# A change to a kernel

A Trainium2 kernel in Tile. Each change is traced through the code before it is run; then its result is given, and at the end why.

## The inputs

From the reference program:

~~~python
D_MODEL = 1024
BATCH = 1
SEQ = 512
DEPTH = 2
GRID_W = 64
CTX_LEN = 256
MIX_WIDTH = D_MODEL
RET_WIDTH = MIX_WIDTH // 2
POOL_WIDTH = MIX_WIDTH - RET_WIDTH
RET_HEADS = 4
RET_HEAD_DIM = RET_WIDTH // RET_HEADS
RET_CHUNK = 128
POOL_WINDOWS = (2, 4, 8, 16)
POOL_GROUPS = len(POOL_WINDOWS)
POOL_GROUP_DIM = POOL_WIDTH // POOL_GROUPS
IN_PROJ_WIDTH = 4 * RET_WIDTH + POOL_WIDTH
IN_PROJ_SPLITS = (RET_WIDTH, 2 * RET_WIDTH, 3 * RET_WIDTH, 4 * RET_WIDTH)
N_GROUPS = 4
EXPERTS_PER_GROUP = 8
N_EXPERTS = N_GROUPS * EXPERTS_PER_GROUP
TOP_K = 2
EXPERT_FF = D_MODEL // 2
MOE_BLOCK = 128
ROPE_BASE = 10000.0
NORM_EPS = 1e-6
kernel_name = "hybrid_retention_pool_hmoe_dit"
_drawn_inputs = setup_inputs
def setup_inputs(seed: int = 0) -> dict:
    key = jax.random.key(seed)
    ks = jax.random.split(key, 24)
    f32 = jnp.float32
    def nrm(k, shape, scale):
        return jax.random.normal(k, shape, f32) * scale
    gamma0 = 1.0 - 2.0 ** (-5.0 - np.arange(RET_HEADS, dtype=np.float32))
    logit0 = jnp.asarray(np.log(gamma0 / (1.0 - gamma0)), f32)
    return {
        "x": nrm(ks[0], (BATCH, SEQ, D_MODEL), 1.0),
        "c": nrm(ks[1], (BATCH, D_MODEL), 1.0),
        "ctx": nrm(ks[2], (BATCH, CTX_LEN, D_MODEL), 1.0),
        "c_ctx": nrm(ks[3], (D_MODEL,), 1.0),
        "ada_w": nrm(ks[4], (DEPTH, D_MODEL, 6 * D_MODEL), 0.5 * D_MODEL ** -0.5),
        "ada_b": nrm(ks[5], (DEPTH, 6 * D_MODEL), 0.02),
        "norm1_g": 1.0 + nrm(ks[6], (DEPTH, D_MODEL), 0.1),
        "w_in": nrm(ks[7], (DEPTH, D_MODEL, IN_PROJ_WIDTH), D_MODEL ** -0.5),
        "decay_fwd": logit0[None, :] + nrm(ks[8], (DEPTH, RET_HEADS), 0.05),
        "decay_bwd": logit0[None, :] + nrm(ks[9], (DEPTH, RET_HEADS), 0.05),
        "pool_w": nrm(ks[10], (DEPTH, POOL_GROUPS, POOL_GROUP_DIM, POOL_GROUP_DIM), POOL_GROUP_DIM ** -0.5),
        "pool_scale": 1.0 + nrm(ks[11], (DEPTH, POOL_WIDTH), 0.1),
        "w_out": nrm(ks[12], (DEPTH, MIX_WIDTH, D_MODEL), MIX_WIDTH ** -0.5),
        "norm2_g": 1.0 + nrm(ks[13], (DEPTH, D_MODEL), 0.1),
        "router_g_w": nrm(ks[14], (DEPTH, D_MODEL, N_GROUPS), D_MODEL ** -0.5),
        "router_g_b": nrm(ks[15], (DEPTH, N_GROUPS), 0.01),
        "router_e_w": nrm(ks[16], (DEPTH, D_MODEL, N_EXPERTS), D_MODEL ** -0.5),
        "router_e_b": nrm(ks[17], (DEPTH, N_EXPERTS), 0.01),
        "exp_w_gate": nrm(ks[18], (DEPTH, N_EXPERTS, D_MODEL, EXPERT_FF), D_MODEL ** -0.5),
        "exp_w_up": nrm(ks[19], (DEPTH, N_EXPERTS, D_MODEL, EXPERT_FF), D_MODEL ** -0.5),
        "exp_w_down": nrm(ks[20], (DEPTH, N_EXPERTS, EXPERT_FF, D_MODEL), EXPERT_FF ** -0.5),
        "final_norm_g": 1.0 + nrm(ks[21], (D_MODEL,), 0.1),
    }
def setup_inputs(seed=0):
    import zlib
    import numpy as np
    out = dict(_drawn_inputs(seed))
    spreads = {}
    factors = {'router_g_b': 32.017, 'router_e_b': 6.64}
    for name, (base, spread) in spreads.items():
        noise = np.random.default_rng([zlib.crc32(name.encode()), seed]).standard_normal(out[name].shape)
        drawn = base * np.exp(spread * noise) if base else spread * noise
        out[name] = __import__('jax').numpy.asarray(drawn.astype(out[name].dtype))
    for name, factor in factors.items():
        out[name] = (out[name] * factor).astype(out[name].dtype)
    return out
~~~

## The kernel

This version passes the check below. Parts that the changes do not touch are left out, as marked.

~~~python
import math
from contextlib import ExitStack
import concourse.bass as bass
import concourse.tile as tile
from concourse import mybir
from concourse._compat import with_exitstack
F32 = mybir.dt.float32
F16 = mybir.dt.float16
BF16 = mybir.dt.bfloat16
I32 = mybir.dt.int32
U32 = mybir.dt.uint32
AF = mybir.ActivationFunctionType
# ... lines 13 to 15 left out
D = 1024
NLAT = 512
NCTX = 256
DEPTH = 2
H = 4
KC = 8
NE = 32
FF = 512
CAP = 96
WS = 64.0
IWS = 1.0 / WS
VS = 1024.0
EPS = 1e-6
KSC = 128.0 ** -0.5
WINS = (2, 4, 8, 16)
# ... lines 31 to 37 stand in the diff
@with_exitstack
def kernel_body(ctx: ExitStack, tc: tile.TileContext, a: dict, out: bass.AP):
    nc = tc.nc
    pc = ctx.enter_context(tc.tile_pool(name="const", bufs=1))
    pg = ctx.enter_context(tc.tile_pool(name="g", bufs=NG))
    prw = ctx.enter_context(tc.tile_pool(name="r", bufs=NR))
    pw = ctx.enter_context(tc.tile_pool(name="w", bufs=10))
    ps_ = ctx.enter_context(tc.tile_pool(name="s", bufs=6))
    pp = ctx.enter_context(tc.tile_pool(name="p", bufs=8, space=bass.MemoryType.PSUM))
    pd = ctx.enter_context(tc.tile_pool(name="d", bufs=1, space=bass.MemoryType.DRAM))
    ctx.enter_context(tc.manual_schedule())
    def G(shape, dt, name):
        return pg.tile(shape, dt, name=name, tag="G")
    def R(shape, dt, name):
        return prw.tile(shape, dt, name=name, tag="R")
    def W(shape, dt, name="wt"):
        return pw.tile(shape, dt, name=name, tag="W")
    def S(shape, dt=F32, name="st"):
        return ps_.tile(shape, dt, name=name, tag="S")
    def P(shape, name="pt"):
        return pp.tile(shape, F32, name=name, tag="P")
    V, A, Q, T = nc.vector, nc.scalar, nc.gpsimd, nc.tensor
    modr = [pd.tile([4, 2, D], F32, name=f"modr{l}") for l in range(DEPTH)]
    xs = [pd.tile([6 * 128, D], F32, name=f"xs{l}") for l in range(DEPTH)]
# ... lines 62 to 66 left out
    def mod_item(l, sec, q):
        return ("mod", l, sec, q), a["ada_w"][l, :, sec * D:(sec + 1) * D].rearrange(
            "(p c) f -> p c f", c=KC)[:, 2 * q:2 * q + 2, :], [128, 2, D]
    def win_item(l, g, hf):
        return ("win", l, g, hf), a["w_in"][l, g, hf * 512:(hf + 1) * 512, :].rearrange(
# ... lines 72 to 85 left out
    ada_plan = [[[] for _ in range(20)]]
    for n in ADA_PE:
        ada_plan[0][n].append(pk.pop(0))
    for n in ADA_DVE:
        ada_plan[0][n].append(mk.pop(0))
    assert not pk and not mk
    mk = [(1, s, q) for s in range(2, 6) for q in range(4)]
    ada_plan.append([[mod_item(*mk[n - 4])] if n > 3 else [] for n in range(20)])
    for l in range(DEPTH):
        if l:
            items += [win_item(l, g, hf) for g in (4, 0) for hf in range(2)]
        else:
            for n in (0, 1, "w0", 2, 3, "w1", 4, 5, 6, 7):
                items.append(win_item(0, 4, int(n[1])) if isinstance(n, str) else ada_item(0, 0, n))
        for n in range(20):
            mi, sub = divmod(n, 4)
            if sub < 2 and l <= mi < 4:
                items.append(win_item(l, MATS[mi + 1], sub))
            if mi == 4 and sub >= 2:
                items.append(wout_item(l, 0, sub - 2))
            items += ada_plan[l][n]
        items += [wout_item(l, 1, 0), wout_item(l, 1, 1)]
        ex = [exp_item(l, e, m, hf) for e in range(NE) for m in range(3) for hf in range(2)]
        items += ex[:2]
        items += ex[2:]
    st = {"nl": 0, "ng": 0, "depth": 4}
    raws = {}
    def pump():
        while st["nl"] < len(items) and st["nl"] - st["ng"] < st["depth"]:
            key, src, shape = items[st["nl"]]
# ... lines 116 to 118 left out
            st["nl"] += 1
    def get(*key):
        assert items[st["ng"]][0] == key, (items[st["ng"]][0], key)
        if key not in raws:
            st["depth"] = max(st["depth"], 1)
            pump()
        t = raws.pop(key)
        st["ng"] += 1
        return t
    cf = pc.tile([128, a["cf"].shape[1]], F32, name="cf")
    cvt = pc.tile([128, 80], F32, name="cv")
# ... lines 130 to 132 left out
    sel = pc.tile([128, KC, 32], F32, name="sel")
# ... lines 134 to 138 left out
    xt = []
    for j in range(2):
        t = G([128, 2, D], F32, "x")
        nc.sync.dma_start(out=t, in_=x_src[j * 256:(j + 1) * 256, :].rearrange("(t p) d -> p t d", p=128))
        xt.append(t)
    nc.sync.dma_start(out=cf[:, 0:CF0], in_=a["cf"][:, 0:CF0])
    st["depth"] = 5
# ... lines 146 to 152 left out
    ident = cslice(128)
# ... lines 154 to 165 left out
    par = pc.tile([128, a["par"].shape[1]], F32, name="par")
    rw = par[:, 0:2 * KC * 36].rearrange("p (l c n) -> p l c n", l=2, c=KC)
    rb = par[:, 576:576 + 72].rearrange("p (l n) -> p l n", l=2)
    psc = par[:, 648:656].rearrange("p (l g) -> p l g", l=2)
    V.memset(sel, 0.0)
    A.activation(sel[:, :, 0:2], cv, AF.Silu)
    ones_c = pc.tile([128, 1], F32, name="ones_c")
    V.memset(ones_c, 1.0 / 128.0)
    mhalf = pc.tile([128, 8], F32, name="mhalf")
    V.memset(mhalf, -0.5)
    ones32 = pc.tile([128, 32], F32, name="ones32")
    V.memset(ones32, 1.0)
# ... lines 178 to 183 stand in the diff
    dneg = pc.tile([128, 128], F32, name="dneg")
    lg = pc.tile([128, 16], F32, name="lg")
    nlg = pc.tile([128, 16], F32, name="nlg")
    lg128 = pc.tile([128, 16], F32, name="lg128")
    cdec = pc.tile([128, 16], F32, name="cdec")
    kdec = pc.tile([128, 16], F32, name="kdec")
    def decay_tables():
        lgx = pc.tile([128, 4, 16], F32, name="lgx")
        u, z, z2, acc = (lgx[:, i, :] for i in range(4))
        V.tensor_scalar(u, dec, -1.0, None, op0=ALU.mult)
        V.tensor_tensor(u, u, dec, op=ALU.max)
        A.activation(u, u, AF.Exp, scale=-1.0)
        V.tensor_scalar(z, u, 2.0, None, op0=ALU.add)
        V.reciprocal(z, z)
        V.tensor_tensor(z, z, u, op=ALU.mult)
        V.tensor_tensor(z2, z, z, op=ALU.mult)
# ... lines 200 to 205 left out
        V.tensor_tensor(acc, acc, z, op=ALU.mult)
        V.tensor_scalar(lg, dec, 0.0, None, op0=ALU.min)
        V.scalar_tensor_tensor(lg, acc, -2.0, lg, op0=ALU.mult, op1=ALU.add)
        V.tensor_scalar(nlg, lg, -1.0, None, op0=ALU.mult)
        V.tensor_scalar(lg128, lg, 128.0, None, op0=ALU.mult)
        A.activation(cdec, lg128, AF.Exp)
        for j in range(4):
            V.tensor_scalar(kdec[:, 4 * j:4 * j + 4], lg[:, 4 * j:4 * j + 4], pcol[:, j % 2:j % 2 + 1], None, op0=ALU.mult)
        A.activation(kdec, kdec, AF.Exp)
    abT = [pc.tile([128, 16, 2], F32, name=f"abT{l}") for l in range(DEPTH)]
    adaps = {}
    ada_late = []
    def ada_chunk(l, s, c):
        first, last = (c % 2 == 0, c % 2 == 1) if s == 0 else (c == 0, c == KC - 1)
        if first:
            adaps[l, s] = P([128, 512], "adap")
        pt = adaps[l, s]
        raw = get("ada", l, s, c)
        for j in range(4):
# ... lines 225 to 228 left out
            T.matmul(pt[32 * j:32 * j + 32, :], lhsT=lhs, rhs=rhs, start=first, stop=last)
# ... lines 230 to 233 left out
        bt = W([128, 512], F32, "adab")
        if s == 0:
            V.tensor_copy(bt, pt)
            ada_late.append((l, c // 2, bt))
            return
        nc.sync.dma_start(out=bt, in_=a["adab1"])
        V.tensor_tensor(bt, pt, bt, op=ALU.add)
# ... lines 241 to 245 left out
    def mod_chunk(l, sec, q):
        nv = 2 if l == 0 or sec < 2 else 1
        raw = get("mod", l, sec, q)
        if q == 0:
            accs[l, sec] = R([128, nv, D], F32, "acc")
        if q == 2 and sec >= 2:
            bt = W([128, 512], F32, "adab")
            nc.sync.dma_start(out=bt[0:64 * nv], in_=a["adab"][l, sec - 2, 0:64 * nv])
            gt = None
            if sec == 4:
                gt = W([128, 512], F32, "adag")
# ... lines 257 to 267 left out
        if q == 3:
            mod_done.append((l, sec, nv))
    mod_done = []
    def mod_sums(keep=0):
        while len(mod_done) > keep:
            l, sec, nv = mod_done.pop(0)
            acc = accs.pop((l, sec))
            if sec < 2:
                pt = P([128, KC, 2], "abp")
                for m in range(KC):
                    for v in range(2):
                        T.matmul(pt[:, m, v:v + 1], lhsT=acc[:, v, m * 128:(m + 1) * 128], rhs=ones32[:, 0:1],
                                 start=True, stop=True)
                o = abT[l].rearrange("p (s m) v -> p s m v", s=2)[:, sec]
                V.tensor_tensor(o, pt, adac[:, l, sec].unsqueeze(2).to_broadcast([128, KC, 2]), op=ALU.add)
                if sec:
                    V.scalar_tensor_tensor(o, o, 1.0, adac[:, l, 2].unsqueeze(2).to_broadcast([128, KC, 2]),
# ... lines 285 to 287 left out
            bt, gt = adabg.pop((l, sec))
            pt = P([128, 512], "adap")
            for j in range(2 * nv):
                T.matmul(pt[32 * j:32 * j + 32, :], lhsT=ones32, rhs=acc[:, j // 2, (j % 2) * 512:(j % 2 + 1) * 512],
                         start=True, stop=True)
            V.tensor_tensor(bt[0:np_], pt[0:np_], bt[0:np_], op=ALU.add)
# ... lines 294 to 297 left out
            for j in range(2 * nv):
                nc.sync.dma_start(out=modr[l][sec - 2, j // 2, (j % 2) * 512:(j % 2 + 1) * 512].unsqueeze(0),
                                  in_=bt[32 * j:32 * j + 1, :])
    def ada_columns():
        while ada_late:
            l, q, bt = ada_late.pop(0)
            tp = P([128, 2, 2, 2], "abp")
            for m in range(4):
                T.matmul(tp[:, m // 2, m % 2, :], lhsT=bt[:, m * 128:(m + 1) * 128], rhs=colsel, start=True, stop=True)
            o = abT[l].rearrange("p (s q m) v -> p s q m v", s=2, q=4)[:, :, q]
            ad = adac[:, l].rearrange("p k (q m) -> p k q m", q=4)
            for sec in range(2):
                V.tensor_tensor(o[:, sec], tp[:, sec], ad[:, sec, q].unsqueeze(2).to_broadcast([128, 2, 2]), op=ALU.add)
            V.scalar_tensor_tensor(o[:, 1], o[:, 1], 1.0, ad[:, 2, q].unsqueeze(2).to_broadcast([128, 2, 2]),
                                   op0=ALU.add, op1=ALU.mult)
    def mod_rows(l, sec, nv=2, tmp_=True):
        t = (R if tmp_ else G)([128, nv, D], F32, "modrow")
        nc.scalar.dma_start(out=t, in_=modr[l][sec, 0:nv].unsqueeze(0).to_broadcast([128, nv, D]))
        return t
    rwa = pc.tile([128, 2, KC, 36], F32, name="rwa")
    rba = pc.tile([128, 2, 36], F32, name="rba")
    def rms(xin, eng=None):
        sq = W([128, D], BF16, "sqj")
        ss = S([128, 1], F32, "ss")
        A.activation(sq, xin, AF.Square, accum_out=ss)
        (eng or V).tensor_scalar(ss, ss, 1.0 / D, EPS, op0=ALU.mult, op1=ALU.add)
        Q.tensor_tensor(ss, ss, mhalf[:, 0:1], op=ALU.pow)
        return ss
    def conv_half(t, hi, lo):
        A.activation(hi, t, AF.Copy, scale=WS)
        V.scalar_tensor_tensor(lo, t, WS, hi, op0=ALU.mult, op1=ALU.subtract)
    convs = {}
    def conv_w(kind, l, g, hf):
        if hf == 0:
            convs[kind, l, g] = (G([128, KC, 512], F16, "whi"), G([128, KC, 512], F16, "wlo"))
        hi, lo = convs[kind, l, g]
        t = get(kind, l, g, hf)
        conv_half(t, hi[:, 4 * hf:4 * hf + 4, :], lo[:, 4 * hf:4 * hf + 4, :])
        pump()
    def mm3(o, lh, ll, rh, rl, first, last):
        T.matmul(o, lhsT=lh, rhs=rh, start=first, stop=False)
        T.matmul(o, lhsT=lh, rhs=rl, start=False, stop=False)
        T.matmul(o, lhsT=ll, rhs=rh, start=False, stop=last)
    def split(hi, lo, src, eng=None):
        A.activation(hi, src, AF.Copy)
        (eng or V).tensor_tensor(lo, src, hi, op=ALU.subtract)
    SEGS = ((0, 0, 4), (1, 4, 2))
    def x_transpose(xtiles, v, chunks, dst):
        nt = SEGS[v][2]
        pts = [P([128, 512], "xT") for _ in chunks]
        for i in range(nt):
            for pt, c in zip(pts, chunks):
                T.transpose(pt[:, i * 128:(i + 1) * 128],
                            xtiles[i // 2][:, i % 2, c * 128:(c + 1) * 128], ident)
        for pt, c in zip(pts, chunks):
            A.copy(dst[c // 4][:, c % 4, :nt * 128] if v == 0 else dst[0][:, c, :], pt[:, :nt * 128])
    def alloc_hT():
        return (G([128, KC, 512], F16, "hTh"), G([128, KC, 512], F16, "hTl"), G([128, 2, KC, 256], F16, "hTc"))
    mod_pend = []
    def mod_flush(keep=0):
        while len(mod_pend) > keep:
            lo, tmp, hi, eng = mod_pend.pop(0)
            eng.tensor_tensor(lo, tmp, hi, op=ALU.subtract)
    def modulate(l, hT, src, v, c, in_sbuf):
# ... lines 362 to 365 left out
        hi = hTh[:, c, :] if v == 0 else hTc[:, 0, c, :]
        lo = hTl[:, c, :] if v == 0 else hTc[:, 1, c, :]
        if in_sbuf:
            V.tensor_scalar(src, src, sc, sh, op0=ALU.mult, op1=ALU.add)
            A.activation(hi, src, AF.Copy)
            tmp = src
        else:
            tmp = W([128, 512], F32, "hmod")[:, :n]
            V.tensor_scalar(tmp, src, sc, sh, op0=ALU.mult, op1=ALU.add)
            A.activation(hi, src, AF.Identity, scale=sc, bias=sh)
        mod_pend.append((lo, tmp, hi, Q if c % 2 else V))
        mod_flush(2)
    def x_transpose_mod(l, xtiles, hT, v, chunks=range(KC)):
        nt = SEGS[v][2]
        gs_ = 4 if v == 0 else 2
        for c0 in chunks[::gs_]:
            pts = [P([128, 512], "xT") for _ in range(gs_)]
            for i in range(nt):
                for c in range(c0, c0 + gs_):
                    T.transpose(pts[c - c0][:, i * 128:(i + 1) * 128],
                                xtiles[i // 2][:, i % 2, c * 128:(c + 1) * 128], ident)
# ... lines 387 to 389 left out
    def norm_in_place(xtiles, eng=None):
        late = None
        for i in range(2 * len(xtiles)):
            xx = xtiles[i // 2][:, i % 2, :]
            ss = rms(xx, eng)
            if late:
                (eng or V).tensor_scalar(late[0], late[0], late[1], None, op0=ALU.mult)
            late = xx, ss
        (eng or V).tensor_scalar(late[0], late[0], late[1], None, op0=ALU.mult)
    def proj_T(hT, wt, col, do_ctx=True, do_lat=True):
        hTh, hTl, hTc = hT
        hi, lo = wt
        sl = slice(col * 128, (col + 1) * 128)
        pl = pcx = None
        if do_lat:
            pl = P([128, 512], "pjl")
            for c in range(KC):
                mm3(pl, hi[:, c, sl], lo[:, c, sl], hTh[:, c, :], hTl[:, c, :], c == 0, c == KC - 1)
        if do_ctx:
            pcx = P([128, 512], "pjc")[:, 0:256]
            for c in range(KC):
                mm3(pcx, hi[:, c, sl], lo[:, c, sl], hTc[:, 0, c, :], hTc[:, 1, c, :], c == 0, c == KC - 1)
        return pl, pcx
    def pool_lat(hT, wt, pls, chunks, groups=range(4)):
        hi, lo = wt
        for c in chunks:
            for g in groups:
                sl = slice(g * 128, (g + 1) * 128)
                mm3(pls[g], hi[:, c, sl], lo[:, c, sl], hT[0][:, c, :], hT[1][:, c, :], c == 0, c == KC - 1)
    def proj_v(hT, wt, vt):
        hTh, hTl, hTc = hT
        hi, lo = wt
        sl = slice(256, 384)
        for t0, nt in ((0, 4), (4, 2)):
            pv = P([128, 4, 128], "pjv")
            for i in range(nt):
                for c in range(KC):
# ... lines 427 to 430 left out
                    mm3(pv[:, i, :], ah, al, hi[:, c, sl], lo[:, c, sl], c == 0, c == KC - 1)
            A.activation(vt[:, t0:t0 + nt, :], pv[:, 0:nt, :], AF.Copy, scale=IWS)
    def rope_out(pl, pcx, dst, sc):
        if pl is not None:
            sw = W([128, 512], F32, "sw")
            for b in range(4):
                A.activation(sw[32 * (b ^ 1):32 * (b ^ 1) + 32, :], pl[32 * b:32 * b + 32, :], AF.Copy, scale=sc)
            V.scalar_tensor_tensor(dst[:, 0:512], pl, sc, cosT, op0=ALU.mult, op1=ALU.mult)
            Q.tensor_tensor(sw, sw, sinT, op=ALU.mult)
            Q.tensor_tensor(dst[:, 0:512], dst[:, 0:512], sw, op=ALU.add)
        if pcx is not None:
            A.activation(dst[:, 512:768], pcx, AF.Copy, scale=sc)
# ... lines 443 to 456 left out
        A.activation(qf, iot, AF.Exp, scale=lg[:, kf:kf + 1], bias=lg[:, kf:kf + 1])
        A.activation(qb, iot, AF.Exp, scale=nlg[:, kb:kb + 1], bias=lg128[:, kb:kb + 1])
        V.tensor_tensor(dm, dm, ident, op=ALU.add)
        return t
    def ret_k(job):
# ... lines 462 to 464 left out
        for t0, nt in ((0, 4), (4, 2)):
# ... lines 466 to 468 left out
            sl, n = slice(t0 * 128, (t0 + nt) * 128), nt * 128
# ... lines 470 to 482 left out
        add = [(pA[:, 2], pA[:, 3])] + [(pB[:, i], pC[:, i]) for i in range(3)]
# ... lines 484 to 488 left out
    def ret_scores(job):
# ... lines 490 to 492 left out
        for t0, nt in job["segs"]:
            pst = P([128, 4, 128], "pS")
            for i in range(nt):
                sl = slice((t0 + i) * 128, (t0 + i + 1) * 128)
# ... lines 497 to 500 left out
        for d, t0, nt in ((0, 0, 4), (1, 0, 4), (0, 5, 1), (1, 4, 1)):
            if t0 >= 4 and len(job["segs"]) < 2:
                continue
            sl = slice(t0 * 128, (t0 + nt) * 128)
            Q.tensor_tensor(r3(rt1[:, d, sl]), r3(qt[:, sl]), dtb[:, 1 + d:2 + d].to_broadcast([128, nt, 128]),
                            op=ALU.mult)
    def ret_o(job):
        vt, gt, rt1, sg_ = job["vt"], job["gt"], job["rt1"], job["st"]
        job["sq"], job["og"] = [], []
        for (t0, nt), sw in zip(job["segs"], job["sw"]):
            po = P([128, 512], "po")
            for i in range(nt):
                t = t0 + i
                sl = slice(t * 128, (t + 1) * 128)
# ... lines 515 to 529 left out
    def ret_mean(job):
        job["rs"] = []
        pm = P([128, 512], "pm")
        for (t0, nt), sq in zip(job["segs"], job["sq"]):
# ... lines 534 to 536 left out
        nt = sum(n for _, n in job["segs"])
# ... lines 538 to 541 left out
    def ret_out(job):
        rs = job["rs"]
        for (t0, nt), og in zip(job["segs"], job["og"]):
# ... lines 545 to 549 left out
            hi, lo = mix_dst(job["mix"], job["h"], t0 * 128, n)
            split(hi, lo, og[:, :n], Q)
    def pool_front(l, g, pl, pcx):
        w = WINS[g]
        nt = 808 if pcx is not None else 528
        pb = G([128, 2, 808], F32, "pb")
# ... lines 556 to 564 left out
        for o, n, src, _ in streams:
# ... lines 566 to 576 left out
        for o, n, _, t0 in streams:
# ... lines 578 to 585 left out
    def pool_mm(pf, mix, pwt):
        l, g, cur, streams = pf
        for o, n, _, t0 in streams:
# ... lines 589 to 592 left out
            hi, lo = mix_dst(mix, 4 + g, t0, n)
            split(hi, lo, tmp[:, :n], Q)
    def mixer(l, hT, ctx_out, pls):
# ... lines 596 to 610 left out
        wt = convs.pop(("win", l, 4))
# ... lines 612 to 633 left out
        for h in range(H):
            wt = convs.pop(("win", l, h))
# ... lines 636 to 670 left out
    def out_and_route(l, mix, job, nt):
# ... lines 672 to 674 left out
        rt = Route(l, nt)
        h2 = []
# ... lines 677 to 680 left out
        XS = {}
        def y_mm(i, n, chunks, last):
            hi, lo = wts[n]
# ... lines 684 to 694 left out
        def load_x(j):
            xx = G([128, 2, D], F32, "xr")
# ... lines 697 to 700 left out
        def resid(i, n, eng):
            v = 0 if i < 4 else 1
            pyt = pys.pop((i, n))[0]
            xx = XS[i // 2][:, i % 2, :]
# ... lines 705 to 707 left out
        def norm2(i, last):
            v = 0 if i < 4 else 1
            xx = XS[i // 2][:, i % 2, :]
            ss = ssx[i]
# ... lines 712 to 714 left out
            for n in range(2):
                sl = slice(n * 512, (n + 1) * 512)
# ... lines 717 to 725 left out
                hi, lo = ht[:, 0, i % 2, sl], ht[:, 1, i % 2, sl]
# ... lines 727 to 730 left out
        def square(i):
            xx = XS[i // 2][:, i % 2, :]
            ssx[i] = rms(xx)
            nc.scalar.dma_start(out=xs[l][i * 128:(i + 1) * 128, :], in_=xx)
        def rt_tr(i, qs):
            for q in qs:
                pt = P([128, 4, 128], "h2p")
# ... lines 738 to 765 left out
        def router_cols():
            n = 2 * nv * KC
            pt = P([128, 512], "rcp")
# ... lines 769 to 772 left out
        def router_prep():
            ab = rcol[0]
            pb = P([128, 512], "rcb")
            for v in range(nv):
# ... lines 777 to 780 left out
                V.tensor_tensor(rba[:, v], pb[:, v * 36:(v + 1) * 36], rb[:, l, :], op=ALU.add)
        def load_rows(v):
            if v == 0:
                rows.append(R([128, nv, D], F32, "modrow"))
                nc.scalar.dma_start(out=rows[0], in_=modr[l][0, 0:nv].unsqueeze(0).to_broadcast([128, nv, D]))
            t = R([128, 2, D], F32, "modrow")
            (nc.sync if v else nc.scalar).dma_start(out=t, in_=modr[l][1:3, v].unsqueeze(0).to_broadcast([128, 2, D]))
            rows.append(t)
# ... lines 789 to 799 left out
        conv_w("wout", l, 1, 0)
        y_mm(1, 0, pools, False)
        router_cols()
        conv_w("wout", l, 1, 1)
        load_x(1)
        wts.append(convs.pop(("wout", l, 1)))
        ret_out(job)
        y_mm(0, 1, heads + pools, False)
        st["depth"] = NR - 2
        conv_e(l, 0, 0, 0)
        router_prep()
        for i in range(nt):
# ... lines 812 to 818 left out
            resid(i, 0, V if lastt else Q)
# ... lines 820 to 828 left out
            elif i:
                rt_mm(i - 1, lastt)
                if not lastt:
                    rt.choose(i - 1)
# ... lines 833 to 838 left out
            if i == 1:
                rt_mm(0)
                rt.choose(0)
            resid(i, 1, V)
            if lastt:
                rt_tr(i, (1,))
                rt_logits(i - 1)
                rt.choose(i - 1)
                break
# ... lines 848 to 854 left out
        st["depth"] = NR
# ... lines 856 to 859 left out
        rt.positions(0, i)
        rt_logits(i)
        pe = W([128, nt, CAP], F16, "pe")
        rt.choose(i, [lambda j=j: make_sel(pe, rt.posm[:, :, 0:1], (j,), V) for j in range(i)])
        g0 = gather_first(h2, pe, nt, range(2))
        new_conv(l, 0, 2)
        low = norm2(i, True)
        rt.positions(i, nt)
        make_sel(pe, rt.posm[:, :, 0:1], (i,), V)
        low()
        g0 += gather_first(h2, pe, nt, range(2, 4))
        conv_lo(lows.pop())
        conv_lo(conv_hi(l, 0, 2, 1))
        return h2, rt, (pe, g0)
    class Route:
        def __init__(self, l, nt):
            self.nt = nt
            self.tmp = G([128, nt, 232], F32, "rtmp")
            self.L = self.tmp[:, :, 0:40]
            V.memset(self.L[:, :, 36:40], -1e30)
            self.ix = W([128, nt, 16], U32, "rix")
            self.oh = W([128, nt, 32], F16, "roh")
            self.v4 = pc.tile([128, nt, 32, 4], F16, name=f"rv{l}", tag="rv")
            self.posm = pc.tile([128, nt, 32], F32, name=f"rp{l}", tag="rp")
            self.ov = pc.tile([128, 6, 32], F32, name=f"ov{l}", tag="ov")
            self.novi = pc.tile([1, 1], I32, name=f"nov{l}")
        def choose(self, i, between=()):
# ... lines 887 to 890 left out
            def gap():
                if between:
                    between.pop(0)()
# ... lines 894 to 909 left out
        def positions(self, i0, i1):
            nt, oh = i1 - i0, self.oh
            pos = P([128, 512], "pos")[:, 0:nt * 32].rearrange("p (t e) -> p t e", e=32)
            for i in range(i0, i1):
                for j in range(i + 1):
                    T.matmul(pos[:, i - i0, :], lhsT=(tri16 if j == i else ones16), rhs=oh[:, j, :],
                             start=(j == 0), stop=(j == i))
            V.scalar_tensor_tensor(self.posm[:, i0:i1], pos, 1.0, oh[:, i0:i1], op0=ALU.add, op1=ALU.mult)
        def values(self):
            nt, tmp, oh, v4 = self.nt, self.tmp, self.oh, self.v4
            g0, o1, o2, tv = tmp[:, :, 56:60], tmp[:, :, 120:152], tmp[:, :, 152:184], tmp[:, :, 184:216]
            gs, w1, w2, ex = (tmp[:, :, 220 + i] for i in range(4))
            def bc(x, n=32):
                return x.unsqueeze(2).to_broadcast([128, nt, n])
            V.tensor_tensor(g0, self.L[:, :, 32:36], bc(tmp[:, :, 40], 4), op=ALU.subtract)
            V.tensor_tensor(ex, tmp[:, :, 49], tmp[:, :, 48], op=ALU.subtract)
            A.activation(g0, g0, AF.Exp)
            A.activation(ex, ex, AF.Exp)
            V.tensor_tensor(o2, oh, o1, op=ALU.subtract)
            V.tensor_tensor(v4[:, :, :, 0], oh, bc(tokv[:, 0:nt]), op=ALU.mult)
            V.tensor_reduce(gs, g0, axis=AX.X, op=ALU.add)
            V.tensor_scalar(w1, ex, 1.0, None, op0=ALU.add)
            V.reciprocal(gs, gs)
            V.reciprocal(w1, w1)
            V.tensor_tensor(w1, w1, gs, op=ALU.mult)
# ... lines 935 to 939 left out
            for q in range(1, 4):
                V.tensor_copy(v4[:, :, :, q], tv)
                if q < 3:
                    V.tensor_tensor(tv, tv, v4[:, :, :, q], op=ALU.subtract)
        def overflow(self):
            nt = self.nt
            cnt = P([128, 512], "cnt")[:, 0:32]
            for j in range(nt):
                T.matmul(cnt, lhsT=ones16, rhs=self.oh[:, j, :], start=(j == 0), stop=(j == nt - 1))
# ... lines 949 to 963 left out
    def make_sel(dst, posb, tiles, eng=None):
        for i in tiles:
            (eng or Q).tensor_scalar(dst[:, i, :], iot1, posb[:, i, :], None, op0=ALU.is_equal)
    def gather_mm(h2, pe, nt, tiles, pts):
        for k, pt in pts:
            q, r = divmod(k, 2)
            for m in range(4):
                c = 4 * q + m
                for i in tiles:
                    T.matmul(pt[:, m, :], lhsT=h2[i // 2][:, r, i % 2, c * 128:(c + 1) * 128],
                             rhs=pe[:, i, :], start=False, stop=(i == nt - 1 and m == 3))
    def gather_first(h2, pe, nt, ks):
        pts = [(k, P([128, 4, CAP], "pgx")) for k in ks]
        for _, pt in pts:
            T.matmul(pt.rearrange("p m n -> p (m n)"), lhsT=zero16[0:1, 0:128], rhs=zero16[0:1, 0:4 * CAP],
                     start=True, stop=False)
        gather_mm(h2, pe, nt, range(nt - 1), pts)
        return pts
    def gather_last(h2, pe, nt, pts):
        gather_mm(h2, pe, nt, (nt - 1,), pts)
        xh = W([128, KC, CAP], F16, "xh")
        xl = W([128, KC, CAP], F16, "xl")
        for k, pt in pts:
            A.copy((xl if k % 2 else xh)[:, 4 * (k // 2):4 * (k // 2) + 4, :], pt)
        return xh, xl
    def gather(h2, pe, nt):
        xh = W([128, KC, CAP], F16, "xh")
        xl = W([128, KC, CAP], F16, "xl")
        for q in range(2):
            for r, dst in ((0, xh), (1, xl)):
                pt = P([128, 4, CAP], "pgx")
                for m in range(4):
                    c = 4 * q + m
                    for i in range(nt):
                        T.matmul(pt[:, m, :], lhsT=h2[i // 2][:, r, i % 2, c * 128:(c + 1) * 128],
                                 rhs=pe[:, i, :], start=(i == 0), stop=(i == nt - 1))
                if r == 0:
                    A.copy(dst[:, 4 * q:4 * q + 4, :], pt)
                else:
                    V.tensor_copy(dst[:, 4 * q:4 * q + 4, :], pt)
        return xh, xl
    def slot_vals(pe, v4e, nt):
        pv = P([128, 512], "psv")
        for i in range(nt):
            T.matmul(pv[0:CAP, 0:4], lhsT=pe[:, i, :], rhs=v4e(i), start=(i == 0), stop=(i == nt - 1))
        sv = S([128, 8], F32, "sv")
        si = S([128, 1], I32, "si")
        V.tensor_copy(sv[0:CAP, 0:1], pv[0:CAP, 0:1])
        V.tensor_reduce(sv[0:CAP, 1:2], pv[0:CAP, 1:4], axis=AX.X, op=ALU.add)
        V.tensor_scalar(sv[0:CAP, 1:2], sv[0:CAP, 1:2], IWS / VS, None, op0=ALU.mult)
        V.tensor_scalar(sv[0:CAP, 2:3], sv[0:CAP, 0:1], 0.5, 8192.0, op0=ALU.is_lt, op1=ALU.mult)
        V.scalar_tensor_tensor(si[0:CAP], sv[0:CAP, 0:1], -1.0, sv[0:CAP, 2:3], op0=ALU.add, op1=ALU.add)
        if nt > 4:
            V.tensor_scalar(sv[0:CAP, 4:5], sv[0:CAP, 0:1], NLAT + 0.5, None, op0=ALU.is_lt)
            V.tensor_scalar(sv[0:CAP, 5:6], sv[0:CAP, 0:1], NLAT + 0.5, None, op0=ALU.is_gt)
        return sv, si
    def gate_up(w, xe, out_ps):
        hi, lo = w
        xh, xl = xe
        for f in range(4):
            sl = slice(f * 128, (f + 1) * 128)
            for c in range(KC):
                mm3(out_ps[:, f, :], hi[:, c, sl], lo[:, c, sl], xh[:, c, :], xl[:, c, :], c == 0, c == KC - 1)
    def act_gate(pg_):
        sg = W([128, 4, CAP], F32, "sg")
        A.activation(sg, pg_, AF.Silu, scale=IWS)
        return sg
    def act_up(pu, sg):
        V.scalar_tensor_tensor(sg, pu, IWS, sg, op0=ALU.mult, op1=ALU.mult)
        at = W([128, 2, 4, CAP], F16, "at")
        A.copy(at[:, 0], sg)
        V.tensor_tensor(at[:, 1], sg, at[:, 0], op=ALU.subtract)
        return at
    def down(w, at, sv, yt):
        hi, lo = w
        for n in range(2):
            pt = P([128, 512], "pdn")
            for f in range(4):
                mm3(pt[0:CAP, :], at[:, 0, f, :], at[:, 1, f, :], hi[:, f, n * 512:(n + 1) * 512],
                    lo[:, f, n * 512:(n + 1) * 512], f == 0, f == 3)
            A.activation(yt[0:CAP, n * 512:(n + 1) * 512], pt[0:CAP, :], AF.Copy, scale=sv[0:CAP, 1:2])
    def gate_rows(yg, sv, g2r, nv):
# ... lines 1046 to 1055 stand in the diff
            gs.append(gn)
        return gs
    def scatter(l, yg, si, gs, eng):
        yt = yg[:, 0, :]
# ... lines 1060 to 1068 stand in the diff
        convs[l, e, m] = (G(shp, F16, "whi"), G(shp, F16, "wlo"))
    def conv_e(l, e, m, hf):
        if hf == 0:
            new_conv(l, e, m)
        hi, lo = convs[l, e, m]
        t = get("exp", l, e, m, hf)
        k_ = 4 if m < 2 else 2
        conv_half(t, hi[:, k_ * hf:k_ * hf + k_, :], lo[:, k_ * hf:k_ * hf + k_, :])
        pump()
    def conv_hi(l, e, m, hf):
        k_ = 4 if m < 2 else 2
        sl = slice(k_ * hf, k_ * hf + k_)
        hi, lo = convs[l, e, m]
        t = get("exp", l, e, m, hf)
        A.activation(hi[:, sl, :], t, AF.Copy, scale=WS)
        return lo[:, sl, :], t, hi[:, sl, :]
    def conv_lo(low):
        lo, t, hi = low
        V.scalar_tensor_tensor(lo, t, WS, hi, op0=ALU.mult, op1=ALU.subtract)
        pump()
    def moe(l, h2, rt, pe0, nt, post_load=None):
        nv = 2 if nt > 4 else 1
        posm, v4 = rt.posm, rt.v4
        pes = {}
        def prep(e):
            pe = W([128, nt, CAP], F16, "pe")
            make_sel(pe, posm[:, :, e:e + 1], range(nt))
            pes[e] = pe
        def front_x(e):
            return gather(h2, pes[e], nt)
        def front_v(e):
            pe = pes.pop(e)
            return slot_vals(pe, lambda i: v4[:, i, e, :], nt)
        def overflow_blocks():
            _, vals = nc.values_load_multi_w_load_instructions(
                rt.novi[0:1, 0:1], engines=mybir.ALL_ENGINES, min_val=0, max_val=16)
            nov = vals[0]
            bc = pc.tile([128, 6], F32, name=f"bc{l}")
            eix = pc.tile([1, 1], I32, name=f"eix{l}")
            V.memset(bc[:, 0:1], -1.0)
            with tc.If(nov > 0):
                with tc.For_i(0, nov) as _i:
                    V.tensor_scalar(bc[:, 0:1], bc[:, 0:1], 1.0, None, op0=ALU.add)
                    cmp, eq = rt.ov[:, 3], rt.ov[:, 4]
                    V.tensor_scalar(cmp, rt.cum, bc[:, 0:1], None, op0=ALU.is_le)
                    V.tensor_reduce(bc[:, 1:2], cmp, axis=AX.X, op=ALU.add)
                    V.tensor_tensor(cmp, cmp, rt.nb, op=ALU.mult)
                    V.tensor_reduce(bc[:, 2:3], cmp, axis=AX.X, op=ALU.add)
                    V.tensor_tensor(bc[:, 3:4], bc[:, 0:1], bc[:, 2:3], op=ALU.subtract)
                    V.tensor_scalar(bc[:, 3:4], bc[:, 3:4], 1.0, float(CAP), op0=ALU.add, op1=ALU.mult)
                    V.tensor_scalar(eq, iot32, bc[:, 1:2], None, op0=ALU.is_equal)
                    V.tensor_copy(eix, bc[0:1, 1:2])
                    _, ev = nc.values_load_multi_w_load_instructions(
# ... lines 1122 to 1136 stand in the diff
                    make_sel(pe, pb, range(nt))
                    xe = gather(h2, pe, nt)
                    sv, si = slot_vals(pe, lambda i: vb[:, i, :], nt)
                    rawb = R([128, 2048], F32, "raw")
                    wb = [G([128, 4096], F16, n) for n in ("whi", "wlo")]
                    def weights(m):
                        hi, lo = (w.rearrange("p (c n) -> p c n", c=KC if m < 2 else 4) for w in wb)
                        nm = ("exp_w_gate", "exp_w_up", "exp_w_down")[m]
                        rr, k_ = (512, 4) if m < 2 else (256, 2)
                        for hf in range(2):
                            raw = rawb.rearrange("p (c n) -> p c n", c=k_)
                            nc.sync.dma_start(out=raw, in_=a[nm][l, bass.ds(ev, 1), hf * rr:(hf + 1) * rr, :].rearrange(
                                "a (c p) f -> p (a c) f", p=128))
                            conv_half(raw, hi[:, k_ * hf:k_ * hf + k_, :], lo[:, k_ * hf:k_ * hf + k_, :])
                        return hi, lo
                    pgt = P([128, 4, CAP], "pgate")
                    gate_up(weights(0), xe, pgt)
                    sg = act_gate(pgt)
                    put = P([128, 4, CAP], "pup")
                    gate_up(weights(1), xe, put)
                    at = act_up(put, sg)
                    wd = weights(2)
                    yg = G([128, 2, D], F32, "ye")
# ... lines 1160 to 1165 stand in the diff
        rt.values()
        g2r = mod_rows(l, 3, nv, False)
        sv = None
# ... lines 1169 to 1175 stand in the diff
                gs = gate_rows(yg, sv, g2r, nv)
            pgt = P([128, 4, CAP], "pgate")
            gate_up(convs.pop((l, e, 0)), xe, pgt)
            sg = act_gate(pgt)
            if nx:
                conv_e(l, e + 1, 0, 0)
                if not early:
                    conv_e(l, e + 1, 0, 1)
            put = P([128, 4, CAP], "pup")
            gate_up(convs.pop((l, e, 1)), xe, put)
            at = act_up(put, sg)
            if sv is None:
                sv, si = front_v(e)
                rt.overflow()
# ... lines 1190 to 1219 stand in the diff
    dtabs = decay_tables()
    next(dtabs)
# ... lines 1222 to 1227 stand in the diff
    x_transpose(xt, 0, range(4), xT)
    hT = alloc_hT()
    def quarter(q):
        for c in (2 * q, 2 * q + 1):
            ada_chunk(0, 0, c)
    def columns(q):
        ada_columns()
        for c in (2 * q, 2 * q + 1):
            modulate(0, hT, xT[c // 4][:, c % 4, :], 0, c, True)
    next(dtabs, None)
    quarter(0)
    wt = convs["win", 0, 4] = (G([128, KC, 512], F16, "whi"), G([128, KC, 512], F16, "wlo"))
    raw = get("win", 0, 4, 0)
    A.activation(wt[0][:, 0:2, :], raw[:, 0:2, :], AF.Copy, scale=WS)
    columns(0)
    V.scalar_tensor_tensor(wt[1][:, 0:2, :], raw[:, 0:2, :], WS, wt[0][:, 0:2, :], op0=ALU.mult, op1=ALU.subtract)
    mod_flush()
    conv_half(raw[:, 2:4, :], wt[0][:, 2:4, :], wt[1][:, 2:4, :])
    pump()
    pls = [P([128, 512], "pjl") for _ in range(4)]
    xc = G([128, 2, D], F32, "x")
    nc.sync.dma_start(out=xc, in_=c_src.rearrange("(t p) d -> p t d", p=128))
    xTc = G([128, KC, 256], F32, "xTc")
    for q in range(1, 4):
        pool_lat(hT, wt, pls, (2 * q - 2,))
        if q < 3:
            x_transpose(xt, 0, (2 * q + 2, 2 * q + 3), xT)
# ... lines 1255 to 1260 left out
        if q == 2:
            st["depth"] = 5
        pool_lat(hT, wt, pls, (2 * q - 1,), (0, 1))
        columns(q)
        mod_flush()
        pool_lat(hT, wt, pls, (2 * q - 1,), (2, 3))
        if q == 1:
            conv_w("win", 0, 4, 1)
        if q == 2:
            norm_in_place([xc])
        if q == 3:
            x_transpose([xc], 1, range(6, KC), [xTc])
    nc.sync.dma_start(out=par, in_=a["par"])
    nc.sync.dma_start(out=cf[:, CF0:], in_=a["cf"][:, CF0:])
    for c in (KC - 2, KC - 1):
        pool_lat(hT, wt, pls, (c,))
        for k in range(4 * (c - 6), 4 * (c - 6) + 4):
            modulate(0, hT, xTc[:, k, :], 1, k, True)
    mod_flush()
# ... lines 1280 to 1293 stand in the diff
    norm_in_place(xt[2:])
    pls = [P([128, 512], "pjl") for _ in range(4)]
    for hf in range(2):
        conv_w("win", 1, 0, hf)
    pool_lat(hT, convs["win", 1, 4], pls, range(4))
    for c in range(4, KC):
        pool_lat(hT, convs["win", 1, 4], pls, (c,))
        x_transpose_mod(1, xt[2:], hT, 1, range(2 * c - 8, 2 * c - 6))
    st["depth"] = 4
    mix, job = mixer(1, hT, False, pls)
    h2, rt, pe0 = out_and_route(1, mix, job, 4)
# ... lines 1305 to 1321 stand in the diff
    ident = np.eye(128, dtype=f)
    inv = (f(10000.0) ** (-np.arange(32, dtype=f) / f(32))).astype(f)
    t = np.arange(512)
    rows, cols = (t // 64).astype(f), (t % 64).astype(f)
    blk, j = p // 32, p % 32
    pos = np.where((blk < 2)[:, None], rows[None, :], cols[None, :]).astype(f)
    ang = (pos * inv[j][:, None]).astype(f)
    cos, sin = np.cos(ang).astype(f), np.sin(ang).astype(f)
    sin = sin * np.where(blk % 2 == 0, f(-1), f(1))[:, None]
    edge = np.ones((4, 16), f)
    for g, w in enumerate(WINS):
# ... lines 1333 to 1348 left out
    return np.concatenate([ident, edge, iot, iot32, iotg, tokv, colsel, pcol, dt, cos, sin], axis=1).astype(f)
def _arrays(inputs):
# ... lines 1351 to 1361 left out
    w = g["w_in"].reshape(DEPTH, D, 5, 4, 128)
    heads = w[:, :, 0:4].transpose(0, 3, 1, 2, 4).reshape(DEPTH, 4, D, 512)
    pool = w[:, :, 4].reshape(DEPTH, 1, D, 512)
# ... lines 1365 to 1379 left out
    o["fng"] = g["final_norm_g"]
    return o
def kernel(**inputs):
# ... lines 1383 to 1390 left out
    o = nc.dram_tensor("out_0_dram", (1, NLAT, D), F32, kind="ExternalOutput").ap()
# ... lines 1392 to 1395 left out
~~~

## The check

Each version is built for the chip and then run in the instruction-level simulator with its race detector on. The run must end, and the outputs must be finite and agree with the reference within bounds. A version can fail by a data race, a semaphore race, a deadlock, NaN or inf, wrong values, a read of memory that it has not written, or a refusal by the build. The simulator fills memory that was never written with NaN and refuses most reads of bytes that still belong to an earlier tile. Tile gives a tile its slot at its first write; tiles of one tag take their slots in the order in which the code first writes them, while other ready work may be reordered; a deadlock over slots is found when the kernel is built.

## Change 1, to the kernel above

~~~diff
--- before.py
+++ after.py
@@ -31,7 +31,6 @@
 NG = 14
 NR = 7
 EARLY_UP = (28, 30)
-OVF = 8
 CF0 = 522
 ADA_PE = [0, 1, 2, 3, 4, 4, 6, 6, 8, 8, 10, 12, 12, 14, 16, 18]
 ADA_DVE = [5, 7, 9, 11, 13, 15, 17, 18]
@@ -178,6 +177,7 @@
     ones16 = pc.tile([128, 128], F16, name="ones16")
     V.memset(ones16, 1.0)
     tri16 = pc.tile([128, 128], F16, name="tri16")
+    ident16 = pc.tile([128, 128], F16, name="ident16")
     zero16 = pc.tile([1, 4 * CAP], F16, name="zero16")
     V.memset(zero16, 0.0)
     dpos = pc.tile([128, 128], F32, name="dpos")
@@ -1046,10 +1046,10 @@
         if nv == 1:
             return [g2r[0:CAP, 0, n * 512:(n + 1) * 512] for n in range(2)]
         gs = []
+        gc = W([128, 512], F32, "gc")[0:CAP, :]
         for n in range(2):
             sl = slice(n * 512, (n + 1) * 512)
             gn = yg[0:CAP, 1, sl]
-            gc = W([128, 512], F32, "gc")[0:CAP, :]
             Q.tensor_tensor(gn, g2r[0:CAP, 0, sl], sv[0:CAP, 4:5].to_broadcast([CAP, 512]), op=ALU.mult)
             Q.tensor_tensor(gc, g2r[0:CAP, 1, sl], sv[0:CAP, 5:6].to_broadcast([CAP, 512]), op=ALU.mult)
             Q.tensor_tensor(gn, gn, gc, op=ALU.add)
@@ -1060,9 +1060,11 @@
         for n in range(2):
             yn = yt[0:CAP, n * 512:(n + 1) * 512]
             eng.tensor_tensor(yn, yn, gs[n], op=ALU.mult)
+        scatter_rows(l, yg, si)
+    def scatter_rows(l, yg, si):
         Q.indirect_dma_start(
             out=xs[l], out_offset=bass.IndirectOffsetOnAxis(ap=si[0:CAP, :1], axis=0),
-            in_=yt[0:CAP, :], in_offset=None, bounds_check=6 * 128 - 1, oob_is_err=False,
+            in_=yg[0:CAP, 0, :], in_offset=None, bounds_check=6 * 128 - 1, oob_is_err=False,
             compute_op=ALU.add)
     def new_conv(l, e, m):
         shp = [128, KC, 512] if m < 2 else [128, 4, 1024]
@@ -1122,15 +1124,15 @@
                         eix[0:1, 0:1], engines=[ET.SP], min_val=0, max_val=NE - 1)
                     ev = ev[0]
                     eqb = eq.unsqueeze(1).to_broadcast([128, nt, 32])
-                    pm = W([128, nt, 32], F32, "pm2")
+                    wt = W([128, 512], F32, "pm2")
+                    pm = wt[:, 0:nt * 32].rearrange("p (t e) -> p t e", e=32)
+                    pb, vf = wt[:, 256:256 + nt].unsqueeze(2), wt[:, 264:264 + nt]
                     V.tensor_tensor(pm, posm, eqb, op=ALU.mult)
-                    pb = W([128, nt, 1], F32, "pb2")
                     V.tensor_reduce(pb[:, :, 0], pm, axis=AX.X, op=ALU.add)
                     V.tensor_scalar(pb[:, :, 0], pb[:, :, 0], bc[:, 3:4], None, op0=ALU.subtract)
                     vb = W([128, nt, 4], F16, "vb2")
                     for q in range(4):
                         V.tensor_tensor(pm, v4[:, :, :, q], eqb, op=ALU.mult)
-                        vf = W([128, nt], F32, "vf2")
                         V.tensor_reduce(vf, pm, axis=AX.X, op=ALU.add)
                         V.tensor_copy(vb[:, :, q], vf)
                     pe = W([128, nt, CAP], F16, "pe")
@@ -1160,6 +1162,41 @@
                     gs = gate_rows(yg, sv, g2r, nv)
                     down(wd, at, sv, yg[:, 0, :])
                     scatter(l, yg, si, gs, V)
+                load_latent(nc.gpsimd)
+        xl = []
+        def load_latent(eng=nc.sync):
+            for i in range(4):
+                eng.dma_start(out=xl[i // 2][:, i % 2, :], in_=xs[l][i * 128:(i + 1) * 128, :])
+        def sel_transposed(pe):
+            pt = P([128, 512], "pst")
+            for i in range(4):
+                T.matmul(pt[0:CAP, i * 128:(i + 1) * 128], lhsT=pe[:, i, :], rhs=ident16, start=True, stop=True)
+            t = W([128, 512], F16, "selT")
+            A.copy(t[0:CAP], pt[0:CAP])
+            return t
+        def last_down(w, at):
+            hi, lo = w
+            yh = G([128, 2, D], F16, "yh")
+            for n in range(2):
+                pt = P([128, 512], "pdn")
+                sl = slice(n * 512, (n + 1) * 512)
+                for f in range(4):
+                    mm3(pt[0:CAP, :], at[:, 0, f, :], at[:, 1, f, :], hi[:, f, sl], lo[:, f, sl], f == 0, f == 3)
+                yn = yg[0:CAP, 0, sl]
+                V.scalar_tensor_tensor(yn, pt[0:CAP, :], sv[0:CAP, 1:2], gs[n], op0=ALU.mult, op1=ALU.mult)
+                A.activation(yh[0:CAP, 0, sl], yn, AF.Copy)
+                (V if n else Q).tensor_tensor(yh[0:CAP, 1, sl], yn, yh[0:CAP, 0, sl], op=ALU.subtract)
+            return yh
+        def add_last(selT, yh):
+            for i in range(4):
+                for n in range(2):
+                    sl = slice(n * 512, (n + 1) * 512)
+                    pt = P([128, 512], "pcm")
+                    for r in range(2):
+                        T.matmul(pt, lhsT=selT[0:CAP, i * 128:(i + 1) * 128], rhs=yh[0:CAP, r, sl],
+                                 start=(r == 0), stop=(r == 1))
+                    xx = xl[i // 2][:, i % 2, sl]
+                    V.tensor_tensor(xx, pt, xx, op=ALU.add)
         st["depth"] = NR
         pes[0], g0 = pe0
         xe = gather_last(h2, pes[0], nt, g0)
@@ -1169,7 +1206,9 @@
         for e in range(NE):
             nx = e + 1 < NE
             early = e >= EARLY_UP[l]
-            if nx and e != OVF:
+            if e == NE - 2:
+                st["depth"] = NR - 1
+            if nx:
                 prep(e + 1)
             yg = G([128, 2, D], F32, "ye")
             if sv is not None:
@@ -1190,30 +1229,34 @@
                 gs = gate_rows(yg, sv, g2r, nv)
             if nx:
                 conv_e(l, e + 1, *((0, 1) if early else (1, 0)))
-                if e != OVF:
-                    xe = front_x(e + 1)
+                xe = front_x(e + 1)
                 if early:
                     conv_e(l, e + 1, 1, 0)
                 conv_e(l, e + 1, 1, 1)
-            elif l == 0:
-                st["depth"] = 4
-                conv_w("win", 1, 4, 0)
-                conv_w("win", 1, 4, 1)
             else:
-                post_load()
+                overflow_blocks()
+                if l == 0:
+                    st["depth"] = 4
+                    conv_w("win", 1, 4, 0)
+                    conv_w("win", 1, 4, 1)
+                yh = last_down(convs.pop((l, e, 2)), at)
+                if l == 0:
+                    scatter_rows(l, yg, si)
+                add_last(selT, yh)
+                break
             down(convs.pop((l, e, 2)), at, sv, yg[:, 0, :])
-            scatter(l, yg, si, gs, Q if nx else V)
-            if e == OVF - 2:
-                st["depth"] = NR - 1
-            if e == OVF:
-                overflow_blocks()
-                st["depth"] = NR
-                prep(e + 1)
-                xe = front_x(e + 1)
+            scatter(l, yg, si, gs, Q)
+            if e == NE - 2:
+                xl += [G([128, 2, D], F32, "xl") for _ in range(2)]
+                load_latent()
+                selT = sel_transposed(pes[e + 1])
+                if post_load:
+                    post_load()
             if nx:
                 sv, si = front_v(e + 1)
                 conv_e(l, e + 1, 2, 0)
                 conv_e(l, e + 1, 2, 1)
+        return xl
     iot1 = pc.tile([128, CAP], F16, name="iot1")
     st["depth"] = NR
     pump()
@@ -1222,6 +1265,7 @@
     norm_in_place(xt)
     V.tensor_scalar(iot1, iot[:, 0:CAP], 1.0, None, op0=ALU.add)
     V.tensor_scalar(tri16, dtab, 0.0, None, op0=ALU.is_gt)
+    V.tensor_copy(ident16, ident)
     V.tensor_scalar(dpos, dtab, 0.0, None, op0=ALU.max)
     V.tensor_scalar(dneg, dtab, -1.0, 0.0, op0=ALU.mult, op1=ALU.max)
     xT = [G([128, 4, 512], F32, "xTl") for _ in range(2)]
@@ -1280,14 +1324,9 @@
     st["depth"] = 4
     mix, job = mixer(0, hT, True, pls)
     h2, rt, pe0 = out_and_route(0, mix, job, 6)
-    moe(0, h2, rt, pe0, 6)
-    xt = []
-    for j in range(3):
-        t = G([128, 2, D], F32, "x")
-        for i2 in range(2):
-            i = 2 * j + i2
-            (nc.scalar if i2 else nc.sync).dma_start(out=t[:, i2, :], in_=xs[0][i * 128:(i + 1) * 128, :])
-        xt.append(t)
+    xt = moe(0, h2, rt, pe0, 6)
+    xt.append(G([128, 2, D], F32, "x"))
+    nc.sync.dma_start(out=xt[2], in_=xs[0][512:768, :].rearrange("(t p) d -> p t d", p=128))
     norm_in_place(xt[:2])
     hT = alloc_hT()
     x_transpose_mod(1, xt[:2], hT, 0)
@@ -1305,17 +1344,17 @@
     fg = []
     def load_fg():
         fg.append(G([128, D], F32, "fg"))
-        nc.scalar.dma_start(out=fg[0], in_=a["fng"].unsqueeze(0).to_broadcast([128, D]))
-    moe(1, h2, rt, pe0, 4, load_fg)
-    xf = []
-    for i in range(4):
-        xx = G([128, D], F32, "xf")
-        (nc.scalar if i % 2 else nc.sync).dma_start(out=xx, in_=xs[1][i * 128:(i + 1) * 128, :])
-        xf.append(xx)
-    for i, xx in enumerate(xf):
-        ss = rms(xx)
-        V.scalar_tensor_tensor(xx, xx, ss, fg[0], op0=ALU.mult, op1=ALU.mult)
-        nc.sync.dma_start(out=out[0, i * 128:(i + 1) * 128, :], in_=xx)
+        nc.sync.dma_start(out=fg[0], in_=a["fng"].unsqueeze(0).to_broadcast([128, D]))
+    xl = moe(1, h2, rt, pe0, 4, load_fg)
+    late = None
+    for i in range(5):
+        if i < 4:
+            xx = xl[i // 2][:, i % 2, :]
+            ss = rms(xx)
+        if late:
+            V.scalar_tensor_tensor(late[0], late[0], late[1], fg[0], op0=ALU.mult, op1=ALU.mult)
+            nc.sync.dma_start(out=out[0, (i - 1) * 128:i * 128, :], in_=late[0])
+        late = xx, ss
 def _constants(np):
     f = np.float32
     p = np.arange(128)
~~~

### Trace

1. The hunks in order.
- `OVF` is removed.
- `ident16` is a new constant tile, [128,128] F16.
- `gate_rows`: one `gc` tile (tag W) serves both halves.
- `scatter` is split and `scatter_rows` holds the accumulating indirect DMA into `xs[l]`.
- Overflow loop: `pm`, `pb`, `vf` become slices of one W tile.
- `load_latent(nc.gpsimd)` is placed inside `tc.If` after the loop. New helpers: `load_latent`, `sel_transposed` (P, W), `last_down` (G, P), `add_last` (P).
- `depth` drops to NR-1 at e=30 and `prep` runs for every `nx`.
- The last expert calls `overflow_blocks`, `last_down`, `add_last`. Trip e=30 allocates two G tiles `xl`, loads them and builds `selT`.
- `ident16` is written by `V.tensor_copy`.
- Layer 1 takes `xt` from `moe(0)` and loads the context rows from `xs[0][512:768]`.
- The final norm works on the returned `xl`.

2. Small operands. `ident16` is written right after `tri16`, from `ident`, long before the first `sel_transposed`. With nt=6, `pm` takes columns 0:192, `pb` 256:262 and `vf` 264:270 of a 512-column tile, so the slices are disjoint. `pb` keeps the shape [128,nt,1], and `pb[:, i, :]` remains an F32 [128,1] scalar. `vf` is rewritten for each q after the copy into `vb`; Tile tracks these dependencies. `gc` is written for n=0, added into `gn`, then rewritten for n=1. The list `gs` holds views of `yg[:,1]`, not of `gc`, so the reuse loses nothing.

3. Does any contribution to the latent rows get lost or doubled? Without overflow:
- Trip e=30 runs `scatter(l, yg, si, gs, Q)`, then `load_latent()`. `xl` holds the residual plus experts 0 to 30.
- Trip e=31 adds expert 31 through `add_last` in SBUF.

With overflow:
- The loop at e=31 scatters extra blocks into `xs[l]`, and `load_latent(nc.gpsimd)` overwrites all four halves of `xl` from `xs[l]`.
- `xs[l]` has no main block of expert 31 yet, because `scatter_rows` comes later in the code.
- `add_last` then adds that block once.

For l=0, `scatter_rows` also adds expert 31 to `xs[0]`, and rows 512:768, read afterwards into `xt[2]`, need it. Each contribution is counted once on both paths.

4. Are the DRAM accesses ordered? The Trainium skill, page "DMA: Bandwidth & Descriptors", states that a DMA reading what an earlier DMA wrote needs the completion semaphore, and that an accumulating DMA beside another access of the same bytes needs it too. `xs[l]` is a pool tile, `pd.tile([6 * 128, D], ...)`, and the scatter names the whole tile, `out=xs[l]`. Tile therefore sees read-after-write for `load_latent` and for `xt[2]`, and write-after-read for the overflow scatters and `scatter_rows`. No manual wait is removed by the diff.

5. `sel_transposed(pes[e + 1])` at e=30. `pes[31]` was made by `prep(31)` at the top of the trip and is popped only by the later `front_v(31)`, so it exists. The lhsT `pe[:, i, :]` is [128,96] and the rhs is [128,128], both F16, which gives `pt[0:96, i*128:(i+1)*128]` equal to the transposed selection. Four matmuls with start=True share one bank. The Trainium skill, page "PSUM — Partial Sum Buffer", says the first flag clears bits and not data, and nothing accumulates here, so all four blocks survive. The copy reads `pt[0:96]` over 512 columns, all written, and `add_last` reads only `selT[0:CAP]`.

6. Values in `last_down`. `yn = (pt * sv[:,1:2]) * gs[n]` equals the old activation scale followed by the multiply in `scatter`. It has one PSUM tensor input, which is legal on VectorE. `sv`, `si` come from `front_v(31)` in trip 30, and `gs` from `gate_rows` at the top of trip 31. For n=0 GpSimd subtracts with SBUF operands only. Do empty slots carry garbage? Their `pe` columns are zero, so the gathered input, `at` and `sv[:,1]` are zero, and `yh` is a written zero. In `add_last` each `pt` is a fresh bank with a two-matmul group over K=96, N=512. Context-token slots have zero `selT` entries in tiles 0 to 3. The hi and lo F16 halves are unscaled: a small `lo` may be subnormal, with an absolute error near 6e-8, far below rows of order 1.

7. G slots, NG=14, l=0 with nt=6. `h2` is indexed `i // 2`, which suggests three tiles; their allocation is left out.
- Trip 30 is early (28). At `xl +=`: `h2` 3, `g2r` 1, up weights of 31 2, gate weights of 31 are 2, and `yg(30)` plus the down weights of 30 are finishing, 3. That is 11, plus 2 `xl` = 13. The down weights of 31 follow once `yg(30)` and the down weights of 30 release, since their readers come earlier: 8+2+2 = 12.
- Trip 31 at `overflow_blocks`: gate and up weights have been consumed. Live are `h2` 3, `g2r` 1, `xl` 2, `yg` 1, down weights 2, which makes 9. The loop needs `wb` 2 and `yg` 1, giving 12.
- Afterwards `h2` is dead: with `g2r` still counted, `xl` 2, `yg`, down 2, `win` 2, `yh` 1 make 9.

`rt.tmp` and `mix` add at most a few while their unseen readers last, and those readers precede the expert loop. For l=1, `h2` shrinks and `fg` adds one. The count stays within 14.

8. W slots, 10. Live across the overflow block are `selT` and `at`; `gc` has finished its reads. Inside are `wt`, `vb`, `pe`, `xh`, `xl`, `sg`, `at`, `gc`, 8 if none were released, giving 10 at the most. The merging of `pm`, `pb`, `vf` and `gc` is what holds it there. In practice `wt` and `vb` die early. `rt.oh` is last read in `overflow()` at e=0, as far as printed. S slots: two outer and two inner tiles of 6.

9. R slots, NR=7. The block needs one `rawb`. `depth` becomes 6 at the top of trip 30, and `pump` loads only while `nl - ng < depth`. The `get` calls of trip 30 bring the outstanding count to 6 or fewer before trip 31, leaving one slot. For l=0 the item after the experts is `win_item(1, 4, 0)`, matching `conv_w("win", 1, 4, 0)`, so the assertion in `get` holds. For l=1 the list ends and no raw remains.

10. Final loop. At i=0 `late` is None; i=1 to 3 finish rows 0:128 to 256:384; i=4 skips the norm and finishes tile 3 into rows 384:512. `fg[0]` is loaded by `post_load()` at e=30. The closure name `xl` in `moe` is bound before `overflow_blocks` runs, and the `xl` in `gather` is a separate local.

11. Weighing. No certain fault appears. The riskiest new access is the rewrite of `xl` inside `tc.If` by `load_latent(nc.gpsimd)`, followed by `add_last`. It is closed by the unconditional `load_latent()` at e=30 and by `xs[l]` being a tracked pool tile. Slot pressure around the block is next, closed by `st["depth"] = NR - 1`. The forecast is a pass.

Verdict before the run: it passes the check (chance of passing: 72 in 100).

### Result

The version passed the check.

## Why change 1 passed

A near version deadlocked:

~~~text
DeadlockException: Deadlock detected!
Tile pm2_16394 (needed by I-16362, BassTileConditionalBlock from kernel.py::1111) is waiting for a slot of tag 'W' of pool 'w' (bufs=10); only 2 of that tag's slots are held (by at_16342, selT_16108), but this control-flow block can't start until as many are free as its body uses.
If the tiles on a line above must be live at the same time, raise bufs= for their tag or give some of them another tag.
  line 1431, in kernel: with tile.TileContext(nc) as tc:
~~~

From that version to this one:

~~~diff
--- before.py
+++ after.py
@@ -1047,8 +1047,8 @@
             return [g2r[0:CAP, 0, n * 512:(n + 1) * 512] for n in range(2)]
         gs = []
+        gc = W([128, 512], F32, "gc")[0:CAP, :]
         for n in range(2):
             sl = slice(n * 512, (n + 1) * 512)
             gn = yg[0:CAP, 1, sl]
-            gc = W([128, 512], F32, "gc")[0:CAP, :]
             Q.tensor_tensor(gn, g2r[0:CAP, 0, sl], sv[0:CAP, 4:5].to_broadcast([CAP, 512]), op=ALU.mult)
             Q.tensor_tensor(gc, g2r[0:CAP, 1, sl], sv[0:CAP, 5:6].to_broadcast([CAP, 512]), op=ALU.mult)
@@ -1163,9 +1163,9 @@
                     down(wd, at, sv, yg[:, 0, :])
                     scatter(l, yg, si, gs, V)
-                load_latent()
+                load_latent(nc.gpsimd)
         xl = []
-        def load_latent():
+        def load_latent(eng=nc.sync):
             for i in range(4):
-                nc.sync.dma_start(out=xl[i // 2][:, i % 2, :], in_=xs[l][i * 128:(i + 1) * 128, :])
+                eng.dma_start(out=xl[i // 2][:, i % 2, :], in_=xs[l][i * 128:(i + 1) * 128, :])
         def sel_transposed(pe):
             pt = P([128, 512], "pst")
~~~

The tightest place is tag 'W' (bufs=10) at the `tc.If` block, which this change moves into the last expert's trip. The rule comes from the message: the block "can't start until as many are free as its body uses". Two slots are held from outside, `at_16342` and `selT_16108`, so 8 are free.

In this version the body allocates `wt` ("pm2"), `vb`, `pe`, `xh`, `xl`, `sg`, `at` and, when nv is 2, one `gc`. That is 8, an exact fit. The near version keeps `gc = W([128, 512], F32, "gc")[0:CAP, :]` inside `for n in range(2)`, so its body uses 9 and 2 + 9 = 11 exceeds 10. The message names `pm2_16394`, the first W tile of the body, as the tile left waiting. Lifting the `gc` line above the loop is what keeps the count at the limit. The other difference, `load_latent(nc.gpsimd)`, allocates no W tile. Tile found the deadlock while building, so no program existed to reach a chip.

The starting kernel also has `gc` inside the loop and more W tiles in the body (14 when nv is 2), yet passes. It has no `selT`, and it calls `overflow_blocks()` after `down`, so `at` is not held across the block. It also skips `prep(e + 1)` and `front_x(e + 1)` before the block at `e == OVF`, so no printed W tile is held across it. How its 14 tiles met the message's rule with 10 slots is not shown by the printed lines; likely the demand is capped at `bufs` (not run).

The trace in hindsight. Step 8 decided it: two held tiles, eight in the body, "giving 10 at the most", credited to the merged tiles. Its aside "In practice `wt` and `vb` die early" suggested slack that the near version's message does not grant: one more `gc` deadlocked. Step 11 ranked the rewrite of `xl` above slot pressure and closed that pressure with the R depth line; W had no margin.

Step 7's sums add up, including "Afterwards ... make 9": 1+2+1+2+2+1 = 9.

Step 7 guessed three `h2` tiles from left-out lines, and step 8 rested on unseen `rt.oh` readers. The pass settles the G, W, S and R doubts for the build.

To carry over. When a change moves a `tc.If` block to a point where more tiles are live, count, for each tag of which slots are held across the block, those slots plus the tiles the body allocates, including those inside helper loops, and compare the sum with `bufs`.
